# A change to a kernel

A Trainium2 kernel in raw Bass. Each change is traced through the code before it is run; then its result is given, and at the end why.

## The inputs

From the reference program:

~~~python
D_MODEL = 1024
BATCH = 1
SEQ = 256
DEPTH = 2
GRID_W = 64
CTX_LEN = 256
N_MIXERS = 2
N_A = (DEPTH + 1) // 2
N_B = DEPTH // 2
MLA_HEADS = 8
QK_NOPE = 128
QK_ROPE = 64
V_DIM = 128
QK_DIM = QK_NOPE + QK_ROPE
Q_LORA = 384
KV_LORA = 256
ROPE_THETA = 10000.0
Q_BLOCK = 128
GM_CHUNK = 128
GM_GROUPS = 8
GM_HALF = 2 * D_MODEL
GM_GROUP_DIM = GM_HALF // GM_GROUPS
FFN_HIDDEN = 4 * D_MODEL
N_MOD = 6
EPS = 1e-6
REL_BUCKETS = 32
REL_MAX_EXACT = 16
REL_MAX_DIST = 128
ATTN_HEADS = 8
GLA_HEADS = 4
GLA_DK = 64
GLA_DV = 128
GLA_RANK = 16
GLA_TAU = 16.0
GLA_CHUNK = 64
SWA_HEADS = ATTN_HEADS
SWA_KV_HEADS = 2
SWA_DH = 64
SWA_WINDOW = 128
MOBA_HEADS = ATTN_HEADS
MOBA_KV_HEADS = 2
MOBA_DH = 128
MOBA_BLOCK = 256
MOBA_TOPK = 3
MOBA_Q_CHUNK = 32
A_WIDTH = GLA_HEADS * GLA_DV
B_WIDTH = SWA_HEADS * SWA_DH
C_WIDTH = MOBA_HEADS * MOBA_DH
EVEN_WIDTH = A_WIDTH + B_WIDTH
EVEN_COLS = 2832
ODD_SPLITS = (C_WIDTH, MOBA_KV_HEADS * MOBA_DH, MOBA_KV_HEADS * MOBA_DH, C_WIDTH)
def setup_inputs(seed=0):
    out = dict(first_inputs(seed))
    for name, value in second_inputs(seed + 1).items():
        if name != "x":
            out[name + "_2"] = value
    return out
def setup_inputs(seed=0):
    import zlib
    import numpy as np
    out = dict(_drawn_inputs(seed))
    spreads = {}
    factors = {'ctx': 2.887,
     'norm_mix_g': 2.79,
     'mla_q_a_norm': 8.0,
     'mla_kv_a_norm': 8.0,
     'mla_q_norm': 8.0,
     'mla_k_norm': 8.0,
     'gm_ln_g': 4.91,
     'gm_ln_b': 8.0,
     'gm_bs': 4.926,
     'norm_gain_2': 3.822,
     'final_gain_2': 2.902,
     'rel_bias_2': 3.108,
     'gla_b_up_2': 3.451,
     'gla_norm_gain_2': 8.0,
     'swa_sinks_2': 8.0}
    for name, (base, spread) in spreads.items():
        noise = np.random.default_rng([zlib.crc32(name.encode()), seed]).standard_normal(out[name].shape)
        drawn = base * np.exp(spread * noise) if base else spread * noise
        out[name] = __import__('jax').numpy.asarray(drawn.astype(out[name].dtype))
    for name, factor in factors.items():
        out[name] = (out[name] * factor).astype(out[name].dtype)
    return out
~~~

## The kernel

This version passes the check below. Parts that the changes do not touch are left out, as marked.

~~~python
import math
import numpy as np
from contextlib import ExitStack
import concourse.bass as bass
from concourse import mybir
P = 128
D = 1024
KT = D // P
S = 256
CTX = 256
SC = S + CTX
H = 8
# ... lines 13 to 28 left out
STAGES = [
# ... lines 30 to 35 left out
    ("even_g", [1] * 8), ("even_out", [1] * 8),
# ... lines 37 to 51 left out
SPLITS = [
    ("ckv", 4), ("mla_o", 8),
    ("ffn0_hid", 32), ("gm_in", 8), ("gm_s", 16), ("ffn1_hid", 32), ("even_o", 8), ("odd_o", 8),
# ... lines 55 to 61 left out
OUT_BANKS = ('even_out', 'odd_out')
# ... lines 63 to 75 left out
    earlier = [max([m + 1 for m in range(max(0, n - 8), n) if banks[m] == banks[n]], default=0)
               for n in range(len(banks))]
# ... lines 78 to 96 left out
def build_program(nc, vecs, consts, gm_rows, c_rows, rel_ext, x_in, ctx_in, ada, weights,
# ... lines 98 to 109 left out
    with hold:
        def sb(name, shape, dt=fp32, stack=hold):
            return stack.enter_context(nc.sbuf_tensor(name, shape, dt))
        def sem(name):
            return hold.enter_context(nc.semaphore(name))
# ... lines 115 to 138 left out
        sq = sb("sq", [P, KT, S])
# ... lines 140 to 178 left out
        late = hold.enter_context(ExitStack())
        bias = sb("bias", [P, 16, S], fp32, late)
        anti = sb("anti", [P, P], fp32, late)
# ... lines 182 to 199 left out
        with ExitStack() as even:
# ... lines 201 to 205 left out
            state = z_state[:, 0:3, :].rearrange("p n (t d) -> p n t d", t=2)
# ... lines 207 to 211 left out
            qe = sb("qe", [P, 2, S], fp32, even)
# ... lines 213 to 215 left out
            av = sb("av", [P, 2, 512], fp32, even)
            att = sb("att", [P, H, P], fp32, even)
# ... lines 218 to 222 left out
            rms_gla = sb("rms_gla", [H, P], fp32, even)
# ... lines 224 to 243 left out
        bank = [hold.enter_context(nc.psum_tensor(f"bank{i}", [P, 512], fp32)) for i in range(8)]
# ... lines 245 to 249 left out
        ws_sum = sq[:, 0:4, :].rearrange("p a (b c) -> p (a b) c", c=P)
        bs_all = sq[:, 4:8, :].rearrange("p a (b c) -> p (a b) c", c=P)
# ... lines 252 to 255 left out
        IN_TILES = {"ffn0": KT, "ffn1": 2 * KT}
        def squares_before(norm):
            return 8 * norm
        def sq_k(h):
            return sq[:, 2 * (h % 4):2 * (h % 4) + 2, :].rearrange("p a b -> p (a b)")
        ident = const[:, 0:P]
# ... lines 262 to 297 left out
        tiles_held = sem("tiles_held")
# ... lines 299 to 328 left out
        g_kv, g_state, g_att, g_att_ready, g_o, g_squared, g_sums, g_std, g_rstd, g_spread = (
            sem("gla_" + n) for n in ("kv", "state", "att", "att_ready", "o", "o_squared",
# ... lines 331 to 338 left out
        def _(sp):
            def load_weights(c, it=None):
# ... lines 341 to 343 left out
                row = c if it is None else ds(c + it * 8, 1)
                src = weights[c] if it is None else weights[row].rearrange("o p n -> (o p) n")
# ... lines 346 to 443 left out
        def _(pe):
# ... lines 445 to 453 left out
            def project(name, k_tiles, a, width=S, tiles=KT, locals_=None, it=None, per=0, a_wait=None,
                        a_sem=split_lo, banks=2):
                c0, n0 = chunk0[name], group0[name]
                for i in (range(len(dict(STAGES)[name])) if locals_ is None else locals_):
                    pe.wait_ge(weight_lo, at(c0 + i + 1, it, 8))
                    for t in range(tiles):
                        g, k = divmod(i * tiles + t, k_tiles)
# ... lines 461 to 463 left out
                        if g == 0 and a_wait is not None:
                            pe.wait_ge(a_sem, a_wait(k))
# ... lines 466 to 471 left out
            def late(name, a, groups, ks=range(KT), a_wait=None, a_sem=split_lo):
                for g in groups:
                    n, c = group0[name] + g, chunk0[name] + g
                    if ks[0] == 0:
                        pe.wait_ge(weight_lo, c + 1)
                        if bank_free[n]:
                            pe.wait_ge(evacuated, bank_free[n])
                    for k in ks:
                        if a_wait is not None:
                            pe.wait_ge(a_sem, a_wait(k))
                        last = split_product(bank[bank_of[n]][:, 0:S], weight(c, k * P, P), a(k), k == 0, k == KT - 1)
                    if ks[-1] == KT - 1:
                        last.then_inc(matmul_steps, 1)
# ... lines 485 to 487 left out
            def project_tokens(name, chunks, banks, a, k_chunk, width, it=None, groups=(), a_wait=None,
# ... lines 489 to 492 left out
                for x_, i in enumerate(chunks):
                    pe.wait_ge(weight_lo, at(c0 + i + 1, it, 8))
                    for tt in range(2):
                        if x_ == 0 and groups:
                            pe.wait_ge(evacuated, groups[tt])
                        for kk in range(k_chunk):
                            k = (x0 + x_) * k_chunk + kk
                            if tt == 0 and a_wait is not None:
                                pe.wait_ge(split_lo, a_wait(k))
# ... lines 502 to 512 left out
            def raw(name):
                return {"a_wait": lambda k: RAW[name] + k + 1, "a_sem": raw_lo, "banks": 4}
            def sum_squares(norm, by_token=False):
# ... lines 516 to 518 left out
                last = pe.matmul(bank[4][:, 0:S], mean[:], sq[:, KT - 1, :], start=False, stop=True)
                if by_token:
                    for tt in range(2):
                        for part in (square_sum[:, tt * P:(tt + 1) * P], sq[:, KT - 1, tt * P:(tt + 1) * P]):
# ... lines 523 to 538 left out
            def first_projections(k):
                pe.wait_ge(weight_lo, k + 1)
                pe.wait_ge(in_lo_done, k + 1)
                for g in range(6):
                    tok = slice(CTX, SC) if g < 3 else slice(0, SC)
                    last = split_product(bank[g][:, 0:S if g < 3 else SC], weight(k, g * P, P),
                                         (in_hi[:, k % 2, tok], in_lo[:, k % 2, tok]), k == 0, k == KT - 1)
# ... lines 546 to 548 left out
            token_squares(0, squared, sq)
# ... lines 550 to 558 left out
            def low_rank_sums():
                for qt in range(2):
                    for k in range(3):
                        last = pe.matmul(bank[7][:, qt:qt + 1], sq[:, k, qt * P:(qt + 1) * P], ones[:, 0:1],
# ... lines 563 to 570 left out
            def query_sums(i):
                pe.wait_ge(evacuated, group0["q_b"] + i + 1)
                n, col, sel = (1, i - 4, ones[:, 0:1]) if i >= 4 else (2, H + 2 * i, const[:, P + 16:P + 18])
                for qt in range(2):
                    at_ = qt * 2 * H + col
                    last = pe.matmul(bank[6][:, at_:at_ + n], sq[:, (i + 3) % 8, qt * P:(qt + 1) * P], sel,
# ... lines 577 to 625 left out
            def key_spread(h):
# ... lines 627 to 630 left out
                head = heads[:, h:h + 1].to_broadcast([H, P])
                pe.matmul(bank[spread_bank(h)][:], head, k_rstd_hi[:], start=True, stop=False)
                pe.matmul(bank[spread_bank(h)][:], head, k_rstd_lo[:], start=False, stop=True).then_inc(k_spread, 1)
            for i in range(2):
                c, n0 = chunk0["kv_b_v"] + i, group0["kv_b_v"] + 4 * i
                pe.wait_ge(weight_lo, c + 1)
                for tt in range(4):
                    tok = slice(tt * P, (tt + 1) * P)
                    pe.wait_ge(evacuated, n0 + tt - 1)
                    for k in range(2):
                        last = split_product(bank[(n0 + tt) % 2][:], weight(c, k * 512, 512),
                                             (ckv_hi[:, k, tok], ckv_lo[:, k, tok]), k == 0, k == 1,
# ... lines 643 to 649 left out
            def latent_scores(u):
                h, qt = divmod(u, 2)
                r = slice((h % 2) * ROPE, (h % 2 + 1) * ROPE)
                tok = slice(qt * P, (qt + 1) * P)
                if u >= 2:
                    pe.wait_ge(latent.logits, u - 1)
                q, k_ = (qn_hi[:, h, tok], qn_lo[:, h, tok]), (kn_hi[:, h, :], kn_lo[:, h, :])
                split_product(bank[4 + u % 2][:], q, k_, True, False)
                pe.wait_ge(qr_spread[max(0, h // 2 - 1)], 16 * (8 if h < 4 else 4))
                both = (om_lo if h % 2 else om_hi)[:, SPREAD_SLOT[h // 2], tok]
                pe.matmul(bank[4 + u % 2][:], both, kpe_lo[:], start=False, stop=False)
                pe.matmul(bank[4 + u % 2][:], qr_lo[r, h // 2, tok], kpe_hi[r, :], start=False,
                          stop=True).then_inc(latent.scores, 1)
            def latent_turn(u):
# ... lines 664 to 666 left out
                for kt in range(4):
                    last = pe.transpose(bank[6 + u % 2][:, kt * P:(kt + 1) * P],
                                        p_mla[:, u % 2, kt * P:(kt + 1) * P], ident)
# ... lines 670 to 692 left out
            run(project("mla_out", 8, lambda k: (om_hi[:, k, :], om_lo[:, k, :]),
                        a_wait=lambda k: split0["mla_o"] + k + 1))
# ... lines 695 to 705 left out
            def ffn(up, down_, split, norm, then_turn):
# ... lines 707 to 713 left out
                with pe.Fori(1, 4) as it:
                    run(project(up, 8, lambda k: (n_hi[:, k, :], normed_low[:, k, :]), locals_=range(8), it=it, per=8,
                                a_wait=lambda k: IN_TILES[split] + k + 1, a_sem=in_lo_done, banks=4))
                with pe.Fori(0, 4) as it:
                    for i in range(8):
                        pe.wait_ge(weight_lo, at(chunk0[down_] + i + 1, it, 8))
                        for t in range(KT):
                            g, k = divmod(i * KT + t, 32)
# ... lines 722 to 737 left out
            with pe.Fori(0, 2) as it:
                for b in range(2):
                    n = group0["gm_v"] + 2 * b
                    project_tokens("gm_v", range(4 * b, 4 * b + 4), (3 - 2 * b - 1, 3 - 2 * b), normed, 2, 512,
                                   it=it, groups=(at(n - 2, it, 4), at(n - 2, it, 4)),
                                   a_wait=(lambda k: split0["gm_in"] + k + 1) if b == 0 else None)
# ... lines 744 to 758 left out
            with pe.Fori(0, 2) as it:
                run(project("gm_out", 16, lambda k: (s_hi[:, k, :], s_lo[:, k, :]), locals_=range(8),
                            it=it, per=4, a_wait=lambda k: split0["gm_s"] + k + 1))
            ffn("ffn1_up", "ffn1_down", "ffn1", 3, lambda: turn_biases(1))
            def scores(att_, heads, u):
                h, qt = divmod(u, 2)
# ... lines 765 to 769 left out
            def turn(att_, u, src):
# ... lines 771 to 773 left out
                for kt in range(u % 2 + 1):
                    last = pe.transpose(bank[6 + u % 2][:, kt * P:(kt + 1) * P],
                                        src[:, u % 2, kt * P:(kt + 1) * P], ident)
# ... lines 777 to 786 left out
            def unit(qt):
                return slice(qt * P, qt * P + (qt + 1) * P)
# ... lines 789 to 795 left out
            def beat_turn(att_, b, probs):
                if b >= 1:
                    pe.wait_ge(att_.turned_read, 2 * b)
                for u in (2 * b, 2 * b + 1):
                    pe.wait_ge(att_.normed, u + 1)
                    for kt in range(u % 2 + 1):
                        last = pe.transpose(bank[6][:, (u % 2 + kt) * P:(u % 2 + kt + 1) * P],
                                            probs[:, u % 2, kt * P:(kt + 1) * P], ident)
                    last.then_inc(att_.turned, 1)
            def beat_values(att_, heads, h, turned, part, paired, i0):
                slot = h // 2 if paired else h
                pe.wait_ge(att_.turned_read, 2 * h + 2)
                if slot >= 1:
                    if paired:
                        pe.wait_ge(tiles_held, slot)
                    else:
                        pe.wait_ge(split_src, written(i0 + slot - 1))
                v = heads(h)[2]
                for qt in range(2):
                    for kt in range(qt + 1):
                        last = pe.matmul(bank[2][part(h), qt * P:(qt + 1) * P], v(kt),
                                         turned[:, (2 * h + qt) % 4, kt, :], start=kt == 0, stop=kt == qt)
                last.then_inc(att_.values, 1)
            def beat(att_, heads, b, probs, turned, part, paired, i0):
                if b < H:
                    beat_scores(att_, heads, b)
                if 1 <= b <= H:
                    beat_turn(att_, b - 1, probs)
                if b >= 2:
                    beat_values(att_, heads, b - 2, turned, part, paired, i0)
            def pair(h):
                return slice((h % 2) * 64, (h % 2 + 1) * 64)
            def window_heads(h):
                r = pair(h)
                return bq[r, h // 2, :], bk[r, :], lambda kt: bv_tok[:, kt, (h % 2) * 64:(h % 2 + 1) * 64]
            def raw_start(name, stage_in, number, part):
                wait = {"a_wait": lambda k: RAW[stage_in] + k + 1, "a_sem": raw_lo}
                late(name, act, [0], **wait)
                sum_squares(number, by_token=True)
                turn_biases(part)
            def window_beat(b):
                beat(window, window_heads, b, prob, prob_t, pair, True, split0["even_o"])
            raw_start("even_s", "even_in", 4, 2)
            late("even_s", act, range(1, 4))
            pe.wait_ge(evacuated, group0["even_s"] + 2)
            for tt in range(2):
                pe.transpose(bank[7][:, tt * P:(tt + 1) * P], bv[:, tt * P:(tt + 1) * P],
                             ident).then_inc(v_turned, 1)
            late("even_s", act, range(4, 6))
            for g in range(5):
                late("even_a", act, [g])
                if g == 0:
                    pe.wait_ge(bias_ready, 6)
                    pe.wait_ge(v_tok, 1)
                    pe.wait_ge(evacuated, group0["even_a"])
                if g == 1:
                    pe.wait_ge(masks_in, 32)
                    pe.wait_ge(evacuated, group0["even_a"] + 1)
                    for t in range(2):
                        pe.matmul(bank[7][:, t * S:(t + 1) * S], w_up[:, t * P:(t + 1) * P], down,
                                  start=True, stop=True).then_inc(g_z, 1)
                window_beat(g)
            pe.wait_ge(g_z_ready, 2)
# ... lines 859 to 866 stand in the diff
                    pe.wait_ge(g_factors, 1)
                    for tt in range(2):
                        for p_ in range(2):
                            last = pe.transpose(bank[3][:, (2 * tt + p_) * P:(2 * tt + p_ + 1) * P],
                                                kl[:, p_, tt * P:(tt + 1) * P], ident)
                    last.then_inc(g_turned, 1)
                    pe.wait_ge(window.logits, 2 * H)
                    for tt in range(2):
                        for h in range(4):
                            at_ = (2 * tt + h // 2) * P
                            pe.matmul(bank[4 + h % 2][:, at_:at_ + P], ke[pair(h), h // 2, tt * P:(tt + 1) * P],
                                      qe[pair(h), h // 2, tt * P:(tt + 1) * P], start=True,
                                      stop=True).then_inc(g_att, 1)
                if g == 1:
                    pe.wait_ge(g_tok, 1)
                    for n in range(3):
                        rows = slice((n % 2) * 64, (n % 2 + 1) * 64)
                        for h in range(4):
                            at_ = (n // 2) * S + (h // 2) * P
                            last = pe.matmul(bank[3 if n == 1 else 7][pair(h), at_:at_ + P],
                                             kl_tok[rows, n // 2, h // 2, (h % 2) * 64:(h % 2 + 1) * 64],
                                             av[rows, n // 2, h * P:(h + 1) * P], start=True, stop=True)
                        last.then_inc(g_kv, 1)
# ... lines 890 to 909 stand in the diff
                        pe.wait_ge(g_squared, h + 1)
# ... lines 911 to 931 stand in the diff
            def block_beat(b):
                beat(blocks, block_heads, b, prob_o, prob_t_o, lambda h: slice(0, P), False, split0["odd_o"])
            def block_values(h):
                beat_values(blocks, block_heads, h, prob_t_o, lambda h: slice(0, P), False, split0["odd_o"])
            def odd_o(k):
                return oo_hi[:, k, :], oo_lo[:, k, :]
            def odd_o_wait(k):
                return split0["odd_o"] + k + 1
            raw_start("odd_g", "odd_in", 5, 3)
            late("odd_g", act, range(1, 8))
            late("odd_k", act, range(2))
            n = group0["odd_v"]
            project_tokens("odd_v", range(2), TOKEN_BANKS["odd_v"], act, 4, S,
                           groups=(bank_free[n], bank_free[n + 1]))
            pe.wait_ge(bias_ready, 8)
            for g in range(8):
                late("odd_q", act, [g])
                if g > 0:
                    pe.wait_ge(evacuated, group0["odd_q"] + g)
                    block_beat(g - 1)
            pe.wait_ge(evacuated, group0["odd_q"] + 8)
            beat_scores(blocks, block_heads, 7)
            late("odd_out", odd_o, range(2), range(4), a_wait=odd_o_wait)
            beat_turn(blocks, 6, prob_o)
            block_values(5)
            late("odd_out", odd_o, range(2, 4), range(4))
            late("odd_out", odd_o, range(2), range(4, 5), a_wait=odd_o_wait)
            beat_turn(blocks, 7, prob_o)
            block_values(6)
            late("odd_out", odd_o, range(2, 4), range(4, 5))
            late("odd_out", odd_o, range(4), range(5, 6), a_wait=odd_o_wait)
            block_values(7)
            late("odd_out", odd_o, range(4), range(6, 7), a_wait=odd_o_wait)
            late("odd_out", odd_o, range(4), range(7, 8), a_wait=odd_o_wait)
            late("odd_out", odd_o, range(4, 8))
            pe.wait_ge(square_sums, 6 * (KT - 2))
            for tt in range(2):
                pe.matmul(bank[4 + 2 * tt][:, 0:1], square_sum[:, tt * P:(tt + 1) * P], mean[:, 0:1],
                          start=True, stop=False)
            pe.wait_ge(squared, squares_before(6) + KT)
            for tt in range(2):
                last = pe.matmul(bank[4 + 2 * tt][:, 0:1], sq[:, KT - 1, tt * P:(tt + 1) * P], mean[:, 0:1],
                                 start=False, stop=True)
            last.then_inc(sums_ready, 1)
            pe.wait_ge(tok_scale, 3)
            for tt in range(2):
                last = pe.matmul(bank[5][:, tt * P:(tt + 1) * P], rstd_tok[:, 2 + tt:3 + tt].to_broadcast([P, P]),
                                 ident, start=True, stop=True)
            last.then_inc(sums_ready, 1)
        @block.scalar
        def _(act):
# ... lines 983 to 993 left out
            def evacuate(name, g, dst, func=ACT.Copy, scale=1.0, width=S, it=None, groups=0, steps=0,
# ... lines 995 to 998 left out
                if square is not None:
                    act.activation(square, src, ACT.Square)
                act.activation(dst, src, func, scale=scale).then_inc(evacuated, 1)
            def root(dst, src, n, wait, value, done):
                act.wait_ge(wait, value)
                act.activation(dst, src, ACT.Sqrt, scale=1.0 / n, bias=eps[0:dst.shape[0], :]).then_inc(done, 1)
            def raw_tile(name, k, g, it=None, groups=0):
                shifted = name in SHIFTED_AFTER
                act.wait_ge(evacuated, at(group0[name] + k + 1, it, groups))
                o = slice(k, k + 1) if it is None else ds(it * groups + k, 1)
                act.activation(act_hi[:, o, 0:S] if shifted else plain_hi[:, o, :], x[:, o, :], ACT.Copy,
                               scale=g(o)).then_inc(raw_hi, 1)
            def square_residual(name, k, it=None, groups=0):
                act.wait_ge(evacuated, at(group0[name] + k + 1, it, groups))
                o = slice(k, k + 1) if it is None else ds(it * groups + k, 1)
                act.activation(sq[:, o, :], x[:, o, :], ACT.Square).then_inc(squared, 1)
            def shift_columns(m):
# ... lines 1016 to 1019 left out
                act.activation(act_hi[:, :, S:S + 2], mods[:, m, :].unsqueeze(2).to_broadcast([P, KT, 2]),
# ... lines 1021 to 1054 left out
            for k in range(KT):
                act.activation(sq[:, k, :], x[:, k, :], ACT.Square).then_inc(squared, 1)
            act.wait_ge(setup, IDS)
            root(std[:, CTX:SC], bank[0][:, 0:S], 1, sums_ready, 1, std_ready)
            root(std[:, 0:CTX], bank[1][:, 0:CTX], 1, sums_ready, 2, std_ready)
            convert(0)
            for k in range(KT):
# ... lines 1062 to 1066 left out
                act.activation(in_f32[:, k % 2, CTX:SC], sq[:, k, :], ACT.Identity, scale=mod_in[:, KT + k, 0:1],
# ... lines 1068 to 1078 left out
            for g in range(3):
                act.wait_ge(matmul_steps, after_group[g])
                act.activation(sq[:, g, :], bank[g][:, 0:S], ACT.Square)
# ... lines 1082 to 1087 left out
            for i in range(6):
                for g in (2 * i, 2 * i + 1):
# ... lines 1090 to 1093 left out
                    if g < 4:
                        evacuate("q_b", g, qr[:, g, :], scale=V("q_g_rope"), square=sq[:, (g + 3) % 8, :], bank_=g)
                    else:
                        act.wait_ge(matmul_steps, after_group[group0["q_b"] + g])
                        act.activation(sq[:, (g + 3) % 8, :], bank[g % 4][:, 0:S], ACT.Square)
                        act.activation(qn_hi[:, g - 4, :], bank[g % 4][:, 0:S], ACT.Copy).then_inc(q_high, 1)
                convert(chunk0["q_b"] + i + 4)
                if i == 1:
                    root(std[:], bank[5][:], KV_LORA, lora_sums, 2, lora_std)
                    act.wait_ge(const_in, 16)
                    act.activation(heads[:], ident[0:H, 0:H], ACT.Copy).then_inc(heads_ready, 1)
# ... lines 1105 to 1110 left out
            for h in range(H):
# ... lines 1112 to 1115 left out
                act.activation(sq_k(h), bank[n % 2][:], ACT.Square).then_inc(k_squared, 1)
# ... lines 1117 to 1130 left out
            root(std[0:H, :], bank[4][0:H, :], QK, k_sums, H, k_std)
# ... lines 1132 to 1147 left out
            for u in range(2 * H):
                h, qt = divmod(u, 2)
# ... lines 1150 to 1155 left out
                for v in ([u - 1] if u > 0 else []) + ([u] if u == 2 * H - 1 else []):
                    hv, qv = divmod(v, 2)
# ... lines 1158 to 1186 left out
            def norm(number, by_token=False):
                root(std[:, 0:S], bank[4][:, 0:S], 1, sums_ready, number + 2, std_ready)
                if by_token:
                    act.activation(rstd_tok[:, 0:2], bank[4][:, S:S + 2], ACT.Sqrt, bias=eps[:]).then_inc(std_tok, 1)
            def ffn(stage, norm_number, shift, g_, after_norm):
# ... lines 1192 to 1195 left out
                for g in range(8):
# ... lines 1197 to 1203 left out
                    act.activation(hid_hi[:, g, :], relu[:, g % 2, :], ACT.Square).then_inc(split_hi, 1)
# ... lines 1205 to 1208 left out
                with act.Fori(1, 4) as it:
                    for g in range(8):
# ... lines 1211 to 1217 left out
                        act.activation(tile_f32[:, i % 4, :], relu[:, g % 2, :], ACT.Square)
                        act.activation(hid_hi[:, ds(it * 8 + g, 1), :], relu[:, g % 2, :],
                                       ACT.Square).then_inc(split_hi, 1)
# ... lines 1221 to 1267 left out
            shift_columns(SHIFT3)
            for t in range(GM // P):
                split(split0["gm_s"] + t, s_hi[:, t, :])
            act.wait_ge(gains, 3)
            with act.Fori(0, 2) as it:
                for j in range(8):
                    if j % 2 == 1:
                        raw_tile("gm_out", j // 2, gain_column(4), it, 4)
                    convert(chunk0["gm_out"] + j + 4, it, 8)
                    if j % 2 == 1:
                        square_residual("gm_out", j // 2, it, 4)
            ffn("ffn1", 3, None, vec_column("norm_gain_2"), lambda: bias_part(1))
            norm(4, by_token=True)
            bias_part(2)
            for g in range(6):
                convert(chunk0["even_s"] + g + 4)
                if g == 4:
                    act.wait_ge(v_turned, 2)
                    act.activation(bv_tok[:], bank[7][:, 0:S].rearrange("p (a b) -> p a b", a=2),
                                   ACT.Copy).then_inc(v_tok, 1)
            def window_beat(b):
                beat(window, logit, prob, prob_t, True, 0.125, b)
            for g in range(5):
                convert(chunk0["even_a"] + g + 4)
                window_beat(g)
                if g == 2:
                    act.wait_ge(g_z_ready, 2)
                    act.activation(zl, z, ACT.Abs).then_inc(act_own, 1)
                    act.wait_ge(act_own, 1)
                    act.activation(zl, zl, ACT.Exp, scale=-1.0).then_inc(act_own, 1)
                    act.wait_ge(act_own, 2)
                    act.activation(zl, zl, ACT.Ln, bias=1.0).then_inc(g_ln, 1)
                if g == 4:
                    act.wait_ge(g_last, 1)
                    act.activation(e_pos[:], cum[:], ACT.Exp, scale=1.0 / TAU)
                    act.activation(e_neg[:], cum[:], ACT.Exp, scale=-1.0 / TAU)
                    act.activation(decay[:, 1], decay[:, 0], ACT.Exp)
            for j in range(4):
                convert(chunk0["even_av"] + j + 4)
                window_beat(5 + j)
                if j == 0:
                    for t in range(2):
                        for n in range(4):
                            tok = slice(n * 64, (n + 1) * 64)
                            ins = act.activation(e_last[:, t, tok], cum[:, t, tok], ACT.Exp, scale=-1.0 / TAU,
                                                 bias=decay[:, 0, t, n:n + 1])
                    ins.then_inc(g_exp, 1)
            act.wait_ge(tok_scale, 1)
            act.wait_ge(evacuated, group0["even_av"])
            for tt in range(2):
                evacuate("even_av", tt, av[:, tt, :], scale=rstd_tok[:, 2 + tt:3 + tt], width=512,
                         bank_=TOKEN_BANKS["even_av"][tt])
# ... lines 1320 to 1325 stand in the diff
                    window_beat(9)
# ... lines 1327 to 1343 stand in the diff
                split(split0["even_o"] + 4 + h, oe_hi[:, 4 + h, :])
            output_projection("even_out", vec_column("norm_gain_2", KT))
            norm(5, by_token=True)
            bias_part(3)
            for g in range(8):
                act.wait_ge(evacuated, group0["odd_g"] + g + 1)
                act.activation(gate_o[:, g, :], gate_o[:, g, :], ACT.Silu).then_inc(gated, 1)
                convert(chunk0["odd_g"] + g + 4)
            for g in range(2):
                convert(chunk0["odd_k"] + g + 4)
            convert(chunk0["odd_v"] + 4)
            act.wait_ge(tok_scale, 2)
            act.wait_ge(evacuated, group0["odd_v"])
            for tt in range(2):
                evacuate("odd_v", tt, cv_o[:, tt, :], scale=rstd_tok[:, 2 + tt:3 + tt], bank_=TOKEN_BANKS["odd_v"][tt])
            convert(chunk0["odd_v"] + 5)
            def block_beat(b):
                beat(blocks, logit_o, prob_o, prob_t_o, False, P ** -0.5, b)
                if b >= 2:
                    split(split0["odd_o"] + b - 2, oo_hi[:, b - 2, :])
            for g in range(8):
                convert(chunk0["odd_q"] + g + 4)
                if g > 0:
                    block_beat(g - 1)
            for b in (7, 8, 9):
                block_beat(b)
            act.activation(std[:, S:S + 1], eps[:], ACT.Sqrt)
            for g in range(KT):
                convert(chunk0["odd_out"] + g + 4)
                square_residual("odd_out", g)
                act.activation(result[:, g, :], x[:, g, :], ACT.Copy, scale=V("final_gain", g, 1)).then_inc(raw_hi, 1)
            act.wait_ge(sums_ready, 8)
            act.activation(rstd_tok[:, 0:1], bank[4][:, 0:1], ACT.Sqrt, bias=eps[:])
            act.activation(rstd_tok[:, 1:2], bank[6][:, 0:1], ACT.Sqrt, bias=eps[:]).then_inc(std_tok, 1)
        @block.vector
        def _(dve):
            own = [0]
            def then(ins):
                own[0] += 1
                ins.then_inc(dve_own, 1)
                dve.wait_ge(dve_own, own[0])
            def convert(c, it=None):
                if c >= n_chunks:
                    return
                slot = c % RING
                dve.wait_ge(weight_hi, at(c + 1, it, 8))
                w = width_of(c)
                dve.tensor_tensor(w_lo[:, slot, 0:w], raw[:, slot, 0:w], w_hi[:, slot, 0:w].bitcast(fp32),
                                  ALU.subtract).then_inc(weight_lo, 1)
            def modulate(a):
                m, o = divmod(a, KT)
                dve.wait_ge(ada_in[a % RING], 16 * (a // RING + 1))
# ... lines 1396 to 1424 left out
            def inverse_root(tok, number):
                dve.wait_ge(std_ready, number)
                then(dve.reciprocal(rstd[:, tok], std[:, tok]))
            def norm(number, by_token=False):
                inverse_root(slice(0, S), number + 2)
# ... lines 1430 to 1437 left out
            def raw_low(r, k, g_, it=None, per=0):
                dve.wait_ge(raw_hi, at(r + k + 1, it, per))
                o = slice(k, k + 1) if it is None else ds(it * per + k, 1)
# ... lines 1441 to 1444 left out
            def shift_low(m, number):
                dve.wait_ge(shift_hi, number)
                dve.tensor_tensor(act_lo[:, :, S:S + 2], mods[:, m, :].unsqueeze(2).to_broadcast([P, KT, 2]),
# ... lines 1448 to 1464 left out
            def first_shift(k):
# ... lines 1466 to 1468 left out
                for row, dst, s_ in ((silu_row, unused[:], 0), (silu_ctx, first_ada(o), 1)):
                    ins = dve.tensor_tensor_reduce(dst, first_ada(o), row[:], 1.0, V("ada_b0", k, 1), ALU.mult, ALU.add,
                                                   mod_in[:, k, s_:s_ + 1])
                ins.then_inc(shift_used, 1)
            def first_gain(k):
                dve.wait_ge(scale_done, k + 1)
                dve.scalar_tensor_tensor(mod_in[:, KT + k, :], bank[6 + k % 2][:, 0:2], V("norm_mix_g", k, 1),
                                         gain[:, 0, k:k + 1].to_broadcast([P, 2]), ALU.mult, ALU.add).then_inc(gained, 1)
# ... lines 1477 to 1483 left out
            for number, tok in ((1, slice(CTX, SC)), (2, slice(0, CTX))):
                dve.wait_ge(std_ready, number)
                dve.reciprocal(rstd[:, tok], std[:, tok]).then_inc(rstd_ready, 1)
# ... lines 1487 to 1521 left out
            for k in range(4):
                tok = slice((k % 2) * S, (k % 2 + 1) * S)
                normed_tile(split0["ckv"] + k, ckv[:, k // 2, tok], V("kv_a_norm", k // 2, 1), rstd[:, tok])
# ... lines 1525 to 1592 left out
            for u in range(2 * H + 4):
                h, qt = divmod(u, 2)
# ... lines 1595 to 1729 left out
            def mixed_tile(t):
# ... lines 1731 to 1734 left out
                then(dve.scalar_tensor_tensor(dst, bank[4 + t % 2][:, 0:S].rearrange("p (n q) -> p n q", n=2),
                                              V("gm_ln_g", t, 1),
                                              (bs_all if t % 2 else mix_bias)[:, t // 2:t // 2 + 1, :].to_broadcast([P, 2, P]), ALU.mult, ALU.add))
# ... lines 1738 to 1784 left out
            def window_rest(b):
                if b < H:
                    beat_probs(window, prob, True, b)
                if b % 2 == 1 and b >= 3:
                    dve.wait_ge(window.values, b - 1)
                    dve.tensor_copy(held[b // 2 - 1], bank[2][:, 0:S]).then_inc(tiles_held, 1)
            for g, dst in enumerate([down, aq[:, 0, :], aq[:, 1, :], ak[:, 0, :], ak[:, 1, :]]):
                evacuate("even_a", g, dst, rows=16 if g == 0 else P)
                window_logits(g)
                convert(chunk0["even_a"] + g + 4)
                window_rest(g)
                if g == 1:
                    dve.wait_ge(g_z, 2)
                    for t in range(2):
                        dve.tensor_scalar(z[:, t, :], bank[7][:, t * S:(t + 1) * S], V("gla_b_up", t, 1), None,
                                          ALU.add).then_inc(g_z_ready, 1)
                if g == 3:
                    dve.wait_ge(g_ln, 1)
                    then(dve.scalar_tensor_tensor(z, z, 0.0, zl, ALU.min, ALU.subtract))
                    then(dve.tensor_tensor_scan(cum[:].rearrange("p a b -> p (a b)"), masks[:, 0:2 * S],
                                                z.rearrange("p a b -> p (a b)"), 0.0, ALU.mult, ALU.add))
                    dve.tensor_scalar(decay[:, 0], cum[:].rearrange("p a (n c) -> p a n c", n=4)[:, :, :, 63],
                                      1.0 / TAU, None, ALU.mult).then_inc(g_last, 1)
            for j in range(4):
                window_logits(5 + j)
                convert(chunk0["even_av"] + j + 4)
                window_rest(5 + j)
                if j == 1:
                    dve.wait_ge(g_exp, 1)
                    dve.scalar_tensor_tensor(qe[:], aq[:], 0.125, e_pos[:], ALU.mult, ALU.mult)
                    dve.tensor_tensor(ke[:], ak[:], e_neg[:], ALU.mult)
                    dve.tensor_tensor(kl[:], ak[:], e_last[:], ALU.mult).then_inc(g_factors, 1)
            dve.wait_ge(att_zero, 1)
            causal = masks[:, 2 * S:2 * S + P].bitcast(mybir.dt.uint32)
            for g in range(8):
                if g == 0:
                    dve.wait_ge(evacuated, group0["even_g"])
                evacuate("even_g", g, gate[:, (g + 4) % 8, :])
                convert(chunk0["even_g"] + g + 4)
                if g == 0:
                    window_rest(9)
                    dve.wait_ge(g_att, 8)
                    for p_ in range(2):
                        dve.copy_predicated(att[:, 4 * p_:4 * p_ + 4, :],
                                            causal.unsqueeze(1).to_broadcast([P, 4, P]),
                                            bank[4 + p_][:].rearrange("p (h c) -> p h c", h=4)).then_inc(g_att_ready, 1)
                if g == 1:
                    dve.wait_ge(g_kv, 3)
                    for n in range(3):
                        kv = bank[3 if n == 1 else 7][:, (n // 2) * S:(n // 2 + 1) * S].rearrange("p (t d) -> p t d", t=2)
                        if n == 0:
                            dve.tensor_copy(state[:, 0, :, :], kv).then_inc(g_state, 1)
                        else:
                            dve.wait_ge(g_state, n)
                            dve.scalar_tensor_tensor(state[:, n, 0, :], state[:, n - 1, 0, :],
                                                     decay[:, 1, 0, n:n + 1], kv[:, 0, :], ALU.mult, ALU.add)
# ... lines 1841 to 1847 stand in the diff
            dve.wait_ge(split_src, written(split0["even_o"] + 3))
            for h in range(4):
                i = split0["even_o"] + 4 + h
                dve.wait_ge(split_lo, i - 3)
                dve.wait_ge(g_spread, 4 * (h // 2) + 4)
                then(dve.scalar_tensor_tensor(o_gla[:, h % 2, :], gate[:, h, :], V("gla_gain"),
                                              bank[6 if h < 2 else 2][:, (h % 2) * S:(h % 2 + 1) * S],
                                              ALU.mult, ALU.mult))
                dve.tensor_tensor(tile_f32[:, i % 4, :], bank[4 + h % 2][:, (h // 2) * S:(h // 2 + 1) * S],
                                  o_gla[:, h % 2, :], ALU.mult).then_inc(split_src, 1)
            output_projection("even_out", RAW["odd_in"], vec_column("norm_gain_2", KT))
            norm(5, by_token=True)
            for g in range(8):
                evacuate("odd_g", g, gate_o[:, g, :])
                convert(chunk0["odd_g"] + g + 4)
            for g in range(2):
                evacuate("odd_k", g, ck_o[:, g, :])
                convert(chunk0["odd_k"] + g + 4)
            for j in range(2):
                convert(chunk0["odd_v"] + j + 4)
            def block_logits(b):
                if b < H:
                    beat_logits(blocks, logit_o, False, P ** -0.5, lambda h: H + h, b)
            def block_rest(b):
                if b < H:
                    beat_probs(blocks, prob_o, False, b)
                if b >= 2:
                    beat_tile(blocks, b - 2, b - 1, split0["odd_o"], gate_o)
            dve.wait_ge(gated, 8 + 8 + 8)
            for g in range(8):
                if g == 0:
                    dve.wait_ge(evacuated, group0["odd_q"])
                evacuate("odd_q", g, cq_o[:, g, :])
                if g > 0:
                    block_logits(g - 1)
                convert(chunk0["odd_q"] + g + 4)
                if g > 0:
                    block_rest(g - 1)
            for b in (7, 8, 9):
                block_logits(b)
                block_rest(b)
            for g in range(KT):
                residual("odd_out", g)
                convert(chunk0["odd_out"] + g + 4)
            dve.wait_ge(std_tok, 3)
            dve.reciprocal(rstd_tok[:, 2:4], rstd_tok[:, 0:2]).then_inc(tok_scale, 1)
            dve.wait_ge(sums_ready, 9)
            for j in range(KT // 2):
                dve.wait_ge(raw_hi, RAW["final"] + 2 * j + 2)
                pair = result[:, 2 * j:2 * j + 2, :]
                dve.tensor_tensor(pair, pair, bank[5][:, 0:S].unsqueeze(1).to_broadcast([P, 2, S]),
                                  ALU.mult).then_inc(out_ready, 1)
        @block.gpsimd
        def _(pool):
# ... lines 1902 to 1904 left out
            def sum_squares(norm):
                for k in range(1, KT - 1):
# ... lines 1907 to 1909 left out
                    pool.tensor_tensor(square_sum[:], sq[:, 0, :] if k == 1 else square_sum[:], sq[:, k, :],
# ... lines 1911 to 1917 left out
            def normalise_inputs(k):
                pool.wait_ge(rstd_ready, 1)
                pool.tensor_tensor(sq[:, k, :], x[:, k, :], rstd[:, CTX:SC], ALU.mult).then_inc(x_normed, 1)
# ... lines 1921 to 1930 left out
            for k in range(4):
                tok = slice((k % 2) * S, (k % 2 + 1) * S)
                split(split0["ckv"] + k, ckv_hi[:, k // 2, tok], ckv_lo[:, k // 2, tok])
# ... lines 1934 to 1969 left out
            pool.dma_start(sq[:, 4:8, :].rearrange("p a b -> p (a b)"), gm_rows.partition_broadcast(P)).then_inc(gm_in, 16)
# ... lines 1971 to 1977 left out
            pool.memset(att[:], 0.0).then_inc(att_zero, 1)
            pool.wait_ge(tiles_held, 4)
            for k in range(4):
                i = split0["even_o"] + k
                pool.wait_ge(gated, 8 + k + 1)
                pool.tensor_tensor(tile_f32[:, i % 4, :], held[k], gate[:, 4 + k, :], ALU.mult).then_inc(split_src, 1)
            split_output("even_o", oe_hi, oe_lo)
# ... lines 1985 to 1987 left out
def constants():
# ... lines 1989 to 1994 left out
    tok = np.arange(S)
    row, col = (tok // 64).astype(np.float32), (tok % 64).astype(np.float32)
    ang_r, ang_c = row[:, None] * inv[None], col[:, None] * inv[None]
# ... lines 1998 to 2004 left out
    for r in range(2):
        f = slice(r * ROPE, (r + 1) * ROPE)
# ... lines 2007 to 2036 left out
def kernel(**inputs):
# ... lines 2038 to 2044 left out
    both = lambda v: np.concatenate([v, v])
# ... lines 2046 to 2064 left out
    aq, ak, av, down, a_gate, bq, bk, bv, b_gate = np.split(
# ... lines 2066 to 2073 left out
    weights = np.concatenate([
# ... lines 2075 to 2084 left out
        chunks_by_token(av, 512), chunks_of(np.concatenate([paired(b_gate), a_gate], 1)), chunks_of(w_out_e),
# ... lines 2086 to 2115 left out
~~~

## The check

Each version is built for the chip and then run in the instruction-level simulator with its race detector on. The run must end, and the outputs must be finite and agree with the reference within bounds. A version can fail by a data race, a semaphore race, a deadlock, NaN or inf, wrong values, a read of memory that it has not written, or a refusal by the build. The simulator fills memory that was never written with NaN and refuses most reads of bytes that still belong to an earlier tile.

## Change 1, to the kernel above

~~~diff
--- before.py
+++ after.py
@@ -859,8 +859,26 @@
             for j in range(4):
                 project_tokens("even_av", [j], TOKEN_BANKS["even_av"], act, 2, 512, chunks_all=4)
                 window_beat(5 + j)
+            def linear_head(h):
+                if h >= 2:
+                    pe.wait_ge(g_squared, h - 1)
+                for tt in range(2):
+                    tok = slice((h // 2) * S + tt * P, (h // 2) * S + (tt + 1) * P)
+                    last = pe.matmul(bank[4 + h % 2][:, tok], av[:, tt, h * P:(h + 1) * P],
+                                     att[:, (h % 2) * 4 + 2 * tt + h // 2, :], start=True, stop=False)
+                    for n in (2 * tt, 2 * tt + 1):
+                        if n > 0:
+                            at_ = (h // 2) * S + n * 64
+                            last = pe.matmul(bank[4 + h % 2][:, at_:at_ + 64],
+                                             state[pair(h), n - 1, h // 2, :],
+                                             qe[pair(h), h // 2, n * 64:(n + 1) * 64], start=False,
+                                             stop=n == 2 * tt + 1)
+                last.then_inc(g_o, 1)
             for g in range(8):
-                late("even_g", act, [g])
+                late("even_g", act, [g], range(0, 4))
+                if g in (4, 5):
+                    linear_head(2 * g - 7)
+                late("even_g", act, [g], range(4, 8))
                 if g == 0:
                     window_beat(9)
                     pe.wait_ge(evacuated, group0["even_av"] + 2)
@@ -890,20 +908,10 @@
                 if g == 3:
                     pe.wait_ge(g_att_ready, 2)
                     pe.wait_ge(g_state, 3)
-                    for h in range(4):
-                        for tt in range(2):
-                            tok = slice((h // 2) * S + tt * P, (h // 2) * S + (tt + 1) * P)
-                            last = pe.matmul(bank[4 + h % 2][:, tok], av[:, tt, h * P:(h + 1) * P],
-                                             att[:, (h % 2) * 4 + 2 * tt + h // 2, :], start=True, stop=False)
-                            for n in (2 * tt, 2 * tt + 1):
-                                if n > 0:
-                                    at_ = (h // 2) * S + n * 64
-                                    last = pe.matmul(bank[4 + h % 2][:, at_:at_ + 64],
-                                                     state[pair(h), n - 1, h // 2, :],
-                                                     qe[pair(h), h // 2, n * 64:(n + 1) * 64], start=False,
-                                                     stop=n == 2 * tt + 1)
-                        last.then_inc(g_o, 1)
-                if g == 5:
+                    linear_head(0)
+                if g == 4:
+                    linear_head(2)
+                if g == 6:
                     pe.wait_ge(window.turned_read, 2 * H)
                     for row in range(H):
                         h, tt = divmod(row, 2)
@@ -911,21 +919,21 @@
                         last = pe.matmul(bank[6][0:H, 0:P], one_column(row), sq[:, h, tt * P:(tt + 1) * P],
                                          start=row == 0, stop=row == H - 1)
                     last.then_inc(g_sums, 1)
-                if g == 7:
-                    pe.wait_ge(g_rstd, 1)
-                    pe.wait_ge(tiles_held, 4)
-                    for row in range(H):
-                        h, tt = divmod(row, 2)
-                        at_ = (h % 2) * S + tt * P
-                        pe.matmul(bank[6 if h < 2 else 2][:, at_:at_ + P], ident[0:H, row:row + 1].to_broadcast([H, P]),
-                                  rms_gla[0:H, :], start=True, stop=True).then_inc(g_spread, 1)
             def even_o(k):
                 return oe_hi[:, k, :], oe_lo[:, k, :]
             def even_o_wait(k):
                 return split0["even_o"] + k + 1
             late("even_out", even_o, range(2), range(4), a_wait=even_o_wait)
+            pe.wait_ge(g_rstd, 1)
+            pe.wait_ge(tiles_held, 4)
+            for row in range(H):
+                h, tt = divmod(row, 2)
+                at_ = (h % 2) * S + tt * P
+                pe.matmul(bank[6 if h < 2 else 2][:, at_:at_ + P], ident[0:H, row:row + 1].to_broadcast([H, P]),
+                          rms_gla[0:H, :], start=True, stop=True).then_inc(g_spread, 1)
             late("even_out", even_o, range(2, 4), range(4))
-            late("even_out", even_o, range(4), range(4, 8), a_wait=even_o_wait)
+            for k in range(4, 8):
+                late("even_out", even_o, range(4), range(k, k + 1), a_wait=even_o_wait)
             late("even_out", even_o, range(4, 8))
             def block_heads(h):
                 return cq_o[:, h, :], ck_o[:, h // 4, :], lambda kt: cv_o[:, kt, (h // 4) * P:(h // 4 + 1) * P]
@@ -1320,6 +1328,10 @@
             def gate_silu(g):
                 act.wait_ge(evacuated, group0["even_g"] + g + 1)
                 act.activation(gate[:, (g + 4) % 8, :], gate[:, (g + 4) % 8, :], ACT.Silu).then_inc(gated, 1)
+            def linear_squares(h):
+                act.wait_ge(g_o, h + 1)
+                act.activation(sq[:, h, :], bank[4 + h % 2][:, (h // 2) * S:(h // 2 + 1) * S],
+                               ACT.Square).then_inc(g_squared, 1)
             for g in range(8):
                 convert(chunk0["even_g"] + g + 4)
                 if g == 0:
@@ -1327,17 +1339,19 @@
                     act.wait_ge(g_turned, 1)
                     act.activation(kl_tok[:], bank[3][:].rearrange("p (a b c) -> p a b c", a=2, b=2),
                                    ACT.Copy).then_inc(g_tok, 1)
-                if g == 4:
+                if g == 3:
                     for i in range(4):
                         gate_silu(i)
-                    for h in range(4):
-                        act.wait_ge(g_o, 4)
-                        act.activation(sq[:, h, :], bank[4 + h % 2][:, (h // 2) * S:(h // 2 + 1) * S],
-                                       ACT.Square).then_inc(g_squared, 1)
-                if g == 6:
-                    root(rms_gla[:], bank[6][0:H, 0:P], P, g_sums, 1, g_std)
+                    linear_squares(0)
+                if g == 4:
+                    linear_squares(1)
+                    linear_squares(2)
+                if g == 5:
+                    linear_squares(3)
                     for h in range(4):
                         split(split0["even_o"] + h, oe_hi[:, h, :])
+                if g == 7:
+                    root(rms_gla[:], bank[6][0:H, 0:P], P, g_sums, 1, g_std)
             for g in range(4, 8):
                 gate_silu(g)
             for h in range(4):
@@ -1841,7 +1855,7 @@
                             dve.scalar_tensor_tensor(state[:, n, 1, :], state[:, n - 1, 1, :],
                                                      decay[:, 1, 1, n:n + 1], kv[:, 1, :], ALU.mult,
                                                      ALU.add).then_inc(g_state, 1)
-                if g == 6:
+                if g == 7:
                     dve.wait_ge(g_std, 1)
                     dve.reciprocal(rms_gla[:], rms_gla[:]).then_inc(g_rstd, 1)
             dve.wait_ge(gated, 8 + 8)
~~~

### Trace

1. Hunks in order.
   - PE, before the `even_g` loop: new `linear_head(h)`, writing `bank[4 + h % 2]` from `av`, `att`, `state`, `qe`. It waits `g_squared >= h - 1` for h >= 2 and increments `g_o`.
   - PE loop: each `even_g` group is split into k 0..3 and k 4..7. Heads 1 and 3 sit between the halves at g=4 and g=5; head 0 comes at the end of g=3, head 2 at the end of g=4.
   - PE: the sums into bank 6 (`g_sums`) move from g=5 to g=6.
   - PE: the spread into banks 6 and 2 (`g_spread`) moves behind the first `even_out` call. k 4..7 of `even_out` groups 0..3 now run k by k.
   - ACT: new `linear_squares(h)`, waiting `g_o >= h + 1`. Gates 0..3 and square 0 go at g=3, squares 1 and 2 at g=4, square 3 and the four splits at g=5, the root at g=7.
   - DVE: the reciprocal of `rms_gla` moves from g=6 to g=7.

2. Does splitting `late` lose a wait or an increment? With `range(0, 4)`, `ks[0] == 0` performs the `weight_lo` and `bank_free` waits, and `ks[-1]` is 3, so there is no increment. With `range(4, 8)` no wait repeats and `ks[-1] == KT - 1` increments `matmul_steps` once. The flags come from `k == 0` and `k == KT - 1`, so each is set once per group.

3. Can a head inside an open `even_g` group clear its written-bits? The Trainium skill's PSUM page says a starting matmul clears the bits of its whole bank over the quadrants it writes. Heads 1 and 3 both start in bank 5. The assignment of `even_g` banks is left out. The printed lines narrow it: `even_g` groups and their evacuations run unordered with the att products in 4/5, `kl` turns in 3, kv in 3/7, sums in 6 and held values in 2. Banks 0 and 1 fit all of these; bank 5 would already conflict with head results there. No printed line puts an open group in bank 5.

4. PE by hand. g=3: `g_att_ready >= 2` and `g_state >= 3`, then head 0 into bank 4, columns 0..255, `g_o`=1. g=4: k 0..3, head 1 into bank 5 (`g_o`=2), k 4..7, then head 2 waits `g_squared >= 1` and writes bank 4, columns 256..511 (`g_o`=3). g=5: k 0..3, head 3 waits `g_squared >= 2`, bank 5 upper half (`g_o`=4), k 4..7. Head 1 needs no new wait against DVE's `copy_predicated` read of bank 5: `g_att_ready` reached 2 before head 0.

5. Does PE write a bank that ACT is reading? Head 2 in bank 4 against square 0: `g_squared` 1 is attached to square 0 itself. Head 3 in bank 5 against square 1: `g_squared` 2. Head 3 may overlap square 2, but that reads bank 4. Square 3 waits for `g_o` 4, after which neither bank is written by PE in the `even_g` loop. Head 1 against square 0 is bank 5 against bank 4. Head 2's start clears the bits of finished head 0, while its data stay. Within a head, tt=0 finishes n=1 before tt=1 starts, as in the removed block.

6. `g_squared` and `g_o`: each has one incrementing engine, ACT and PE, every increment tied to its own instruction. The waits 1, 2 and the later `h + 1` up to 4 each follow from a definite instruction. Totals remain 4.

7. Is there a cycle between ACT and PE? The slot wait in ACT's `convert` is left out; take the strict form, in which `convert` of chunk g+4 needs PE group g complete.
   - ACT g=3 needs group 3, then `evacuated` for groups 0..3, then `g_o` 1. DVE's evacuation of group 3 needs only group 3. Square 0 therefore never needs g=4 on PE, and head 2 proceeds.
   - ACT g=4 needs group 4, whose k 4..7 follow head 1, which has no wait. Square 1 then frees head 3; square 2 needs head 2, freed by square 0.
   - ACT g=5 needs group 5, whose second half follows head 3. That needs only square 1 from ACT g=4. No cycle.

8. Splits at ACT g=5: their tiles come from Pool, which waits `tiles_held >= 4` and `gated >= 8 + k + 1`. The fourth held copy is DVE's `window_rest(9)` at g=0, and gates 0..3 are silued at ACT g=3. Neither depends on ACT g=5 or later. Could `oe_hi`, if it shares storage, now be overwritten early? ACT has passed `g_o >= 4`, so all head reads are over; the allocation of `oe_hi` is left out.

9. `sq[:, 0:4, :]` is now written from g=3, before heads 1..3 read their operands. Does an operand share it? `av`, `att` and `qe` have their own `sb` calls and `state` is a view of `z_state`. `held` is left out, but before the change Pool's read of it was already unordered against the squares.

10. Sums at PE g=6: `window.turned_read >= 16` protects bank 6, and `g_squared >= h + 1` finishes at 4, supplied by ACT g=5. Could ACT g=6 `convert` block it? That needs PE group 6, issued before the sums. ACT g=7 needs PE group 7, which needs evacuation of group 5 if banks alternate; DVE does that with no `g_std` wait in its path. Then root waits `g_sums >= 1`.

11. DVE g=7 evacuates group 7 and performs `convert` before `g_std >= 1`. ACT's `convert` precedes root in the same trip. So weight chunks `even_out` 0..3 are available and `g_rstd` is given. Root and reciprocal meet through `g_std`, PE through `g_rstd`.

12. PE after the loop: `even_out` groups 0 and 1, k 0..3, wait for `split_lo` of the first four tiles. Pool produces those after ACT g=5; they need no spread. Then `g_rstd >= 1` and `tiles_held >= 4`, and the spread writes bank 6 (rows 0..3) and bank 2 (rows 4..7). Root's read of bank 6 is behind `g_rstd`, the last read of bank 2 behind `tiles_held`.

13. Does the spread's `start=True` hit open output groups 0 and 1? `OUT_BANKS` assignment is left out. In the removed order, groups 0..3 opened while DVE could still be reading spread banks 6 and 2 and head banks 4 and 5, with only `bank_free` from evacuations as guard. That leaves 0, 1, 3 and 7. The odd layer, if assigned alike, also keeps four open groups across `block_values` in bank 2 and `beat_turn` in bank 6.

14. DVE's last tiles wait `g_spread` 4, 4, 8, 8. Bank 6 is complete at 4, and PE then writes bank 2, another bank. DVE's wait on `split_lo` for tiles 0..3 does not need the spread, so PE reaching the spread late makes no loop. Reads of banks 4/5 by DVE follow `g_spread`, hence `g_rstd`, the sums, and all squares.

15. The k-by-k loop waits `split0["even_o"] + k + 1` for k 4..7. Only k=7 increments `matmul_steps`, once for each of groups 0..3 in order, so the count and its meaning stand. Tiles 4..7 come from DVE, which needs the spread already issued. Groups 4..7 start after tile 7 is split, so DVE has finished with banks 2, 4, 5 and 6.

16. Legality: shapes, slices and engines of the moved matmuls, squares and root are those of the removed lines; `pair`, `state` and `qe` exist where `linear_head` uses them.

17. Weighing: no race, cycle or lost count follows from the printed lines. The riskiest access is head 2 or 3 writing a bank whose other half ACT squares; `pe.wait_ge(g_squared, h - 1)` closes it. What remains open is the hidden bank table and storage of `oe_hi`, both constrained by the earlier order. The forecast is that the version should pass.

Verdict before the run: it passes the check (chance of passing: 90 in 100).

### Result

The version passed the check. It also gave the right result on a Trainium2 chip.

## Why change 1 passed

A near version failed with a data race:

~~~text
PsumBankConflict: PSUM bank conflict (core 0): PE WRITE(bank4) and the earlier Activation READ(bank4) both use PSUM bank 4, partitions 0-31, and nothing orders them: the earlier instruction is Activation instruction #778 and engine PE is only synchronized with Activation instructions through #771.
Prior Instruction I-8254 : ACT Activation wait:S[gla_o]>=1 out=[dt.float32@sq_set:[[2048, 128], [1, 256]]] in=[dt.float32@bank4_set:[[512, 128], [1, 256]], 0, 1, 0] func=ActivationFunctionType.Square  update:S[gla_o_squared]++1
[cut]
~~~

From that version to this one:

~~~diff
--- before.py
+++ after.py
@@ -861,4 +861,6 @@
                 window_beat(5 + j)
             def linear_head(h):
+                if h >= 2:
+                    pe.wait_ge(g_squared, h - 1)
                 for tt in range(2):
                     tok = slice((h // 2) * S + tt * P, (h // 2) * S + (tt + 1) * P)
~~~

The weakest place is a bank shared by two heads. `bank[4 + h % 2]` puts heads 0 and 2 in bank 4 and heads 1 and 3 in bank 5. The change lets ACT square head 0 after `g_o` reaches 1, while PE goes on to head 2.

Head 2 writes columns 256..511 and square 0 reads columns 0..255. The bytes are disjoint, but the PSUM skill page says that two engines collide on one bank and quadrant even at disjoint columns.

`pe.wait_ge(g_squared, h - 1)` under `if h >= 2` orders them. Head 2 waits for 1, which square 0 itself increments; head 3 waits for 2, from square 1.

The near version lacks only those two lines. Its message names a PE write to bank 4 against an ACT Square that waits `gla_o` >= 1, reads 256 elements of bank 4 and raises `gla_o_squared`. That is square 0. PE was ordered only through Activation #771 and the read is #778. The PE instruction is not identified; it is likely the first matmul of `linear_head(2)`. The same pair in bank 5, head 3 against square 1, was not run.

The trace in hindsight. The forecast was right, and step 5 decided it: it pairs head 2 with square 0 and head 3 with square 1, and closes them with `g_squared` 1 and 2, the ordering whose absence the near run reports. Steps 4 and 6 recount correctly.

Steps 3 and 13 infer the banks of `even_g` and `even_out` from neighbouring use, step 7 assumes a strict form of the unseen ACT `convert`, step 8 leaves the storage of `oe_hi` open, step 9 that of `held`, and step 10 assumes that banks alternate. The pass settles these doubts for the checker: no conflict, race or hang arose. The correct chip result agrees, though it does not prove each ordering by itself.

To carry over. When a batch of PSUM results is split so that a reader on another engine starts after each one, list which results share a bank and check that the writer waits for the read of the earlier result in that bank, even where the columns are disjoint.
